# Two-layer trunk with windowed attention, Fourier mixing and gated merges

A Trainium2 kernel in Tile, and a series of changes to it. Each change is traced through the code, then its result is given.

The kernel runs two layers over three 512-token chunks, one of a prompt and two of a sample, with tokens on the free axis and 128 features on the partitions. Most fp32 matmuls are made of three `F32R` products of high and low parts; the two sample chunks share a seven-product block scheme in `Pair`. Python generators emit the code: `run` steps a main generator and interleaves a second one at a given start and rate, so these numbers fix the code order between them. SBUF tiles come mostly from tag `act` (45 slots) and tag `scr` (16 slots), PSUM tiles from `mm`, `sc`, `o` and `misc`, and results between stages pass through DRAM tiles such as `GU`, `U`, `FX` and `PL`. Tile derives the waits that the data needs from the accesses in code order, DRAM tiles included.

## The inputs

The reference program's inputs, by name, type and shape:

~~~text
x_prompt: float32 [1, 512, 1024]
x_sample: float32 [1, 1024, 1024]
p_prompt: float32 [2, 1, 512, 256]
p_sample: float32 [2, 1, 1024, 256]
ln1: float32 [2, 1024]
w_in: float32 [2, 1024, 4352]
sink: float32 [2, 8]
w_fmix: float32 [2, 4, 128, 128]
w_ao: float32 [2, 512, 1024]
w_fo: float32 [2, 512, 1024]
w_out: float32 [2, 1024, 1024]
w_pe: float32 [2, 256, 1024]
ln_pg: float32 [2, 1024]
w_pg: float32 [2, 1024, 1024]
ln_f: float32 [1024]
~~~

## The kernel

This version passes the check below.

~~~python
import math
from contextlib import ExitStack
import numpy as np
import concourse.bass as bass
import concourse.tile as tile
from concourse import mybir
from concourse._compat import with_exitstack
F32 = mybir.dt.float32
F32R = mybir.dt.float32r
I32 = mybir.dt.int32
AF = mybir.ActivationFunctionType
ALU = mybir.AluOpType
PSUM = bass.MemoryType.PSUM
DRAM = bass.MemoryType.DRAM
P = 128
D = 1024
KD = D // P
DEPTH = 2
T = 512
SEQS = ((0, 512, (0,)), (1, 1024, (1, 2)))
CHUNK_SEQ = (0, 1, 1)
CHUNK_POS = (0, 0, 512)
NCH = 3
EPS = 1e-6
MT_K, MT_V, MT_Q, MT_GA, MT_U, MT_GF, MT_G = 0, 1, 2, 6, 10, 14, 18
NMT = 34
PAIR = (1, 2)
BUFS = dict(act=45, scr=16, tiny=12, stat=20)
PS_BUFS = dict(mm=3, sc=2, o=1, misc=2)
@with_exitstack
def trunk(ctx: ExitStack, tc: tile.TileContext, x, p, w_in, w_af, w_out, w_pe, w_pg, w_fm,
          ln, sink, rope, ident, mask, dftc, tab0, tab1, alt, y):
    nc = tc.nc
    V, S, G, PE, SY = nc.vector, nc.scalar, nc.gpsimd, nc.tensor, nc.sync
    cpool = ctx.enter_context(tc.tile_pool(name="const", bufs=1))
    sb = ctx.enter_context(tc.tile_pool(name="sb", bufs=1))
    ps = ctx.enter_context(tc.tile_pool(name="ps", bufs=1, space=PSUM))
    dr = ctx.enter_context(tc.tile_pool(name="dr", bufs=1, space=DRAM))
    count, turn = [0], [0]
    def nm(s):
        count[0] += 1
        return f"{s}{count[0]}"
    def sbt(shape, dt, tag, bufs=None):
        return sb.tile(shape, dt, tag=tag, name=nm(tag), bufs=bufs or BUFS[tag])
    def scr():
        return sbt([P, T], F32, "scr")
    def big(shape, dt=F32):
        return sbt(shape, dt, "act")
    def pst(tag):
        return ps.tile([P, T], F32, tag=tag, name=nm(tag), bufs=PS_BUFS[tag])
    def any_ps():
        turn[0] += 1
        return pst(("mm", "sc", "mm", "sc", "mm", "o")[turn[0] % 6])
    def mm_ps():
        return pst("mm")
    def dram(shape, name):
        return dr.tile(shape, F32, tag=name, name=name)
    def f(t):
        return t.bitcast(F32)
    def hi_lo(hi, lo, src, lo_eng):
        S.copy(hi, src)
        lo_eng.tensor_tensor(lo, src, f(hi), op=ALU.subtract)
    def halves(src, lo_eng):
        t = big([P, 2, T], F32R)
        hi_lo(t[:, 0, :], t[:, 1, :], src, lo_eng)
        return t
    def mm3_steps(out, ws, xs, each):
        n = len(ws)
        for i, ((wh, wl), (xh, xl)) in enumerate(zip(ws, xs)):
            PE.matmul(out, wh, xh, start=i == 0, stop=False)
            PE.matmul(out, wh, xl, start=False, stop=False)
            PE.matmul(out, wl, xh, start=False, stop=i == n - 1)
            if (i + 1) % each == 0 and i + 1 < n:
                yield
    def mm3(out, ws, xs):
        for _ in mm3_steps(out, ws, xs, len(ws)):
            pass
    def const(src, shape, name):
        t = cpool.tile(shape, F32, tag=name, name=name)
        SY.dma_start(t, src)
        return t
    ln_sb = const(ln, [P, 5, KD], "ln_sb")
    mean_sb = cpool.tile([P, 1], F32, tag="mean_sb", name="mean_sb")
    V.memset(mean_sb, 1.0 / D)
    ident_sb = cpool.tile([P, P], F32, tag="ident_sb", name="ident_sb")
    mask_sb = cpool.tile([P, 3 * P], F32, tag="mask_sb", name="mask_sb")
    sink_sb = cpool.tile([P, DEPTH, 8], F32, tag="sink_sb", name="sink_sb")
    nsink_sb = cpool.tile([P, DEPTH, 8], F32, tag="nsink_sb", name="nsink_sb")
    dftc_sb = cpool.tile([P, 2, 2, P], F32R, tag="dftc_sb", name="dftc_sb")
    alt_sb = cpool.tile([P, 2], F32R, tag="alt_sb", name="alt_sb")
    def late_constants():
        SY.dma_start(mask_sb, mask)
        SY.dma_start(sink_sb, sink.partition_broadcast(P))
        V.tensor_scalar_mul(nsink_sb, sink_sb, -1.0)
        raw = big([P, 2, P])
        SY.dma_start(raw, dftc)
        hi_lo(dftc_sb[:, :, 0, :], dftc_sb[:, :, 1, :], raw, V)
        raw = big([P, 2])
        SY.dma_start(raw, alt)
        V.tensor_copy(alt_sb, raw)
    H = [dram([KD, P, T], f"h{c}") for c in range(NCH)]
    Q = [dram([P, 8, T], f"q{c}") for c in range(NCH)]
    K = [dram([P, 2, 2, s[1]], f"k{s[0]}") for s in SEQS]
    VV = [dram([s[1] // P, P, 2 * P], f"v{s[0]}") for s in SEQS]
    U = [dram([4, P, s[1]], f"u{s[0]}") for s in SEQS]
    GU = [dram([8, P, T], f"gu{c}") for c in range(NCH)]
    GT = [dram([2 * KD, P, T], f"gt{c}") for c in range(NCH)]
    FX = [dram([P, 8, T], f"fx{c}") for c in range(NCH)]
    CW = dram([P, 2, 2, 4 * P], "cw")
    TAB = [dram([P, 4, 2, s[1] // 512, s[1] // 4], f"tab{s[0]}") for s in SEQS]
    PL = [[dram([KD, P, T], f"pl{l}{c}") for c in range(NCH)] for l in range(DEPTH)]
    class Weights:
        def __init__(self, sources, engs):
            self.sources, self.engs, self.raw, self.w, self.at = sources, engs, {}, {}, 0
        def load(self, i):
            if i < len(self.sources):
                self.raw[i] = big([P, KD, P])
                for r in (slice(0, 4), slice(4, 8)):
                    SY.dma_start(self.raw[i][:, r], self.sources[i][:, r])
        def split(self, i):
            if i < len(self.sources):
                self.w[i] = []
                for r, eng in zip((slice(0, 4), slice(4, 8)), self.engs):
                    t = big([P, 2, 4, P], F32R)
                    hi_lo(t[:, 0], t[:, 1], self.raw[i][:, r], eng)
                    self.w[i] += [(t[:, 0, k, :], t[:, 1, k, :]) for k in range(4)]
        def start(self):
            self.load(0)
            self.load(1)
            self.split(0)
        def get(self):
            i = self.at
            self.at += 1
            self.load(i + 2)
            self.split(i + 1)
            return self.w.pop(i)
    class Pair:
        ORDER = ("A11", "S2", "S1", "S3", "A12", "A22", "S4")
        def __init__(self, sources):
            self.sources, self.a, self.w = sources, {}, {}
        def load(self, p):
            if 2 * p < len(self.sources):
                r0, r1 = big([P, KD, P]), big([P, KD, P])
                SY.dma_start(r0, self.sources[2 * p])
                SY.dma_start(r1, self.sources[2 * p + 1])
                self.a[p] = dict(A11=r0[:, :4], A12=r0[:, 4:], A21=r1[:, :4], A22=r1[:, 4:])
        def prepare(self, n):
            for b in range(len(self.w), min(n + 1, 7 * (len(self.sources) // 2))):
                p, i = divmod(b, 7)
                a, name = self.a[p], self.ORDER[i]
                if name == "S2":
                    a["S1"], a["S2"] = sbt([P, 4, P], F32, "scr"), sbt([P, 4, P], F32, "scr")
                    G.tensor_tensor(a["S1"], a["A21"], a["A22"], op=ALU.add)
                    G.tensor_tensor(a["S2"], a["S1"], a["A11"], op=ALU.subtract)
                elif name == "S3":
                    a["S3"] = sbt([P, 4, P], F32, "scr")
                    G.tensor_tensor(a["S3"], a["A11"], a["A21"], op=ALU.subtract)
                elif name == "S4":
                    a["S4"] = a["S2"]
                    G.tensor_tensor(a["S4"], a["A12"], a["S2"], op=ALU.subtract)
                t = big([P, 2, 4, P], F32R)
                hi_lo(t[:, 0], t[:, 1], a[name], V if i % 2 else G)
                self.w[b] = [(t[:, 0, k, :], t[:, 1, k, :]) for k in range(4)]
        def steps(self, p, x, finish, lead):
            a, b, c = pst("mm"), pst("mm"), pst("mm")
            def product(i, bank, xs, first):
                if i == 2:
                    self.load(p + 1)
                self.prepare(7 * p + i + lead)
                for k, ((wh, wl), (xh, xl)) in enumerate(zip(self.w[7 * p + i], x[xs])):
                    for n, (w, v) in enumerate(((wh, xh), (wh, xl), (wl, xh))):
                        PE.matmul(bank, w, v, start=first and k == 0 and n == 0, stop=k == 3 and n == 2,
                                  skip_group_check=True)
                    if k == 1:
                        yield
            yield from product(0, a, "B11", True)
            s1 = scr()
            S.copy(s1, a)
            yield
            yield from product(1, b, "T2", True)
            q = scr()
            V.tensor_tensor(q, b, s1, op=ALU.add)
            yield
            yield from product(2, c, "T1", True)
            yield
            yield from product(3, b, "T3", False)
            v = scr()
            V.tensor_tensor(v, b, s1, op=ALU.add)
            yield
            yield from product(4, a, "B21", False)
            finish(0, 0, a, False)
            V.tensor_tensor(v, c, v, op=ALU.add)
            finish(1, 1, v, True)
            yield
            yield from product(5, b, "T4", False)
            V.tensor_tensor(s1, b, s1, op=ALU.add)
            finish(1, 0, s1, True)
            yield
            yield from product(6, c, "B22", False)
            V.tensor_tensor(q, c, q, op=ALU.add)
            finish(0, 1, q, True)
            yield
    late = []
    def after(n, fn):
        late.append([n, fn])
    def tick():
        due = [e for e in late if e[0] <= 1]
        late[:] = [e for e in late if e[0] > 1]
        for e in late:
            e[0] -= 1
        for _, fn in due:
            fn()
    def split(h, gain, k):
        t = big([P, 2, T], F32R)
        g = ln_sb[:, gain, k : k + 1]
        S.activation(t[:, 0, :], h, AF.Copy, scale=g)
        V.scalar_tensor_tensor(t[:, 1, :], h, g, f(t[:, 0, :]), op0=ALU.mult, op1=ALU.subtract)
        return t[:, 0, :], t[:, 1, :]
    class Norm:
        def __init__(self):
            self.acc = None
        def add(self, h, eng=G):
            if self.acc is None:
                self.acc = scr()
                S.activation(self.acc, h, AF.Square)
            else:
                sq = scr()
                S.activation(sq, h, AF.Square)
                eng.tensor_tensor(self.acc, self.acc, sq, op=ALU.add)
        def stats(self):
            st = pst("misc")
            for j in range(4):
                PE.matmul(st[:, j : j + 1], self.acc[:, j * P : (j + 1) * P], mean_sb, start=True, stop=True)
            v, r, z = (sbt([P, 4], F32, "tiny") for _ in range(3))
            V.tensor_scalar(v, st[:, 0:4], EPS, None, op0=ALU.add)
            V.tensor_scalar(r.bitcast(I32), v.bitcast(I32), 1, None, op0=ALU.arith_shift_right)
            V.tensor_scalar(r.bitcast(I32), r.bitcast(I32), -1.0, float(0x5F3759DF), op0=ALU.mult, op1=ALU.add)
            for _ in range(3):
                V.scalar_tensor_tensor(z, r, -0.5, r, op0=ALU.mult, op1=ALU.mult)
                V.tensor_tensor(z, z, v, op=ALU.mult)
                V.scalar_tensor_tensor(r, z, 1.5, r, op0=ALU.add, op1=ALU.mult)
            self.r = r
        def scale(self):
            rb_ps, r = pst("misc"), self.r
            for j in range(4):
                PE.transpose(rb_ps[:, j * P : (j + 1) * P], r[:, j : j + 1].to_broadcast([P, P]), ident_sb)
            rb = scr()
            V.tensor_copy(rb, rb_ps)
            return rb
    def normed(h, k, gain, rb):
        V.scalar_tensor_tensor(h, h, ln_sb[:, gain, k : k + 1], rb, op0=ALU.mult, op1=ALU.mult)
    def two(t):
        return t[:, 0, :], t[:, 1, :]
    def pair_parts(x, b11, b12, b21, b22):
        t1, t2 = scr(), scr()
        x["B11"].append(two(halves(b11, V)))
        G.tensor_tensor(t1, b12, b11, op=ALU.subtract)
        G.tensor_tensor(t2, b22, t1, op=ALU.subtract)
        x["T2"].append(two(halves(t2, V)))
        x["T1"].append(two(halves(t1, V)))
        G.tensor_tensor(b12, b22, b12, op=ALU.subtract)
        x["T3"].append(two(halves(b12, V)))
        x["B21"].append(two(halves(b21, V)))
        G.tensor_tensor(b21, b21, t2, op=ALU.subtract)
        x["T4"].append(two(halves(b21, V)))
        x["B22"].append(two(halves(b22, V)))
    def pair_normed(x, gain, rbs, tile, rows):
        for k in rows:
            hs = [[tile(i, kk) for i in range(2)] for kk in (k, k + 4)]
            for j in range(2):
                for i in range(2):
                    normed(hs[j][i], k + 4 * j, gain, rbs[i])
            yield
            pair_parts(x, hs[0][0], hs[0][1], hs[1][0], hs[1][1])
            yield
    class Projection:
        def __init__(self, l, chunks):
            self.rope = {}
            for i in range(2):
                for c in chunks:
                    self.rope[c, i] = big([P, 2, T])
                    at = slice(CHUNK_POS[c], CHUNK_POS[c] + T)
                    SY.dma_start(self.rope[c, i], rope[i, :, :, at].rearrange("i p t -> p i t"))
        def roped(self, out, c, i):
            a, b = scr(), scr()
            V.tensor_tensor(a, out, self.rope[c, i][:, 0, :], op=ALU.mult)
            V.stream_shuffle(b, out, [j ^ 8 if i else j ^ 1 for j in range(32)])
            G.tensor_tensor(b, b, self.rope[c, i][:, 1, :], op=ALU.mult)
            V.tensor_tensor(a, a, b, op=ALU.add)
            return halves(a, V)
        def transposed(self, a, c):
            s, pos = CHUNK_SEQ[c], CHUNK_POS[c]
            tp = pst("misc")
            for j in range(4):
                PE.transpose(tp[:, j * P : (j + 1) * P], a[:, j * P : (j + 1) * P], ident_sb)
            t = big([P, 4, 4, 64], F32R)
            tv = tp.rearrange("p (j h d) -> p j h d", j=4, h=2)
            S.copy(t[:, :, 0:4:3, :], tv)
            V.tensor_tensor(t[:, :, 1:3, :], tv, f(t[:, :, 0:4:3, :]), op=ALU.subtract)
            SY.dma_start(VV[s][pos // P : pos // P + 4].rearrange("j p d -> p j d"),
                         f(t).rearrange("p j h d -> p j (h d)"))
        def finish(self, m, c, out, in_sbuf):
            s, pos = CHUNK_SEQ[c], CHUNK_POS[c]
            def copied():
                if in_sbuf:
                    return out
                a = scr()
                S.copy(a, out)
                return a
            if m == MT_K:
                t = self.roped(out, c, 0)
                for r in (0, 64):
                    for kv in range(2):
                        SY.dma_start(K[s][r : r + 64, kv, :, pos : pos + T], f(t)[64 * kv : 64 * kv + 64])
            elif m == MT_V:
                a = copied()
                after(1, lambda: self.transposed(a, c))
            elif m < MT_GA:
                t = self.roped(out, c, 1) if m == MT_Q else halves(out, V)
                for i in range(2):
                    r = 64 * i + 16 * (m - MT_Q)
                    SY.dma_start(Q[c][r : r + 16].rearrange("d h t -> (d h) t"), f(t)[:, i, :])
            elif MT_U <= m < MT_GF:
                SY.dma_start(U[s][m - MT_U, :, pos : pos + T], copied())
            elif m < MT_G:
                b = scr()
                S.activation(b, out, AF.Tanh, scale=0.5)
                V.scalar_tensor_tensor(b, b, 1.0, out, op0=ALU.add, op1=ALU.mult)
                SY.dma_start(GU[c][m - MT_GA if m < MT_U else 4 + m - MT_GF], b)
            else:
                a = out if in_sbuf else scr()
                S.activation(a, out, AF.Tanh, scale=0.5)
                SY.dma_start(GT[c][m - MT_G], a)
    def first_prompt(parts):
        us, n = [], Norm()
        for k in range(0, KD, 2):
            us.append(big([P, 2, T]))
            SY.dma_start(us[-1], x[0, k : k + 2].rearrange("k p t -> p k t"))
        yield
        for k in range(KD):
            n.add(us[k // 2][:, k % 2, :], V)
            yield
        n.stats()
        yield
        yield from prompt_normed(parts, 0, n, us)
    def prompt_normed(parts, l, n, hs):
        rb = n.scale()
        yield
        for k in range(KD):
            h = hs[k // 2][:, k % 2, :]
            normed(h, k, l, rb)
            parts.append(two(halves(h, V)))
            yield
    def project_prompt(l, parts, ws):
        p = Projection(l, (0,))
        for m in range(NMT):
            w, out = ws.get(), mm_ps()
            yield from mm3_steps(out, w, parts, 2)
            tick()
            p.finish(m, 0, out, False)
            yield
    def project_pair(l, x, ws):
        p = Projection(l, PAIR)
        for m in range(0, NMT, 2):
            for _ in ws.steps(m // 2, x, lambda i, j, out, sb: p.finish(m + i, PAIR[j], out, sb),
                              4 if m < MT_GA else 2):
                tick()
                yield
    def mixed(c, tiles, parts):
        for k in tiles:
            t = scr()
            SY.dma_start(t, FX[c][:, k, :])
            yield
            parts[c].append(two(halves(t, V)))
    def merge(l, chunks, parts, ws, bank, groups):
        last = l == DEPTH - 1
        merged = {c: [] for c in chunks}
        outs = {c: [] for c in chunks}
        for m in range(KD):
            w = ws.get()
            for c in chunks:
                ga, gf = scr(), scr()
                SY.dma_start(ga, GT[c][2 * m])
                SY.dma_start(gf, GT[c][2 * m + 1])
                ao, fo = bank(), bank()
                mm3(ao, w[:4], parts[c][:4])
                yield
                mm3(fo, w[4:], parts[c][4:])
                V.scalar_tensor_tensor(ga, ga, 1.0, ao, op0=ALU.add, op1=ALU.mult)
                V.scalar_tensor_tensor(gf, gf, 1.0, fo, op0=ALU.add, op1=ALU.mult)
                if len(chunks) == 1:
                    G.tensor_tensor(gf, ga, gf, op=ALU.add)
                    outs[c].append(two(halves(gf, V)))
                else:
                    if m % 2 == 0:
                        merged[c].append(big([P, 2, T]))
                    G.tensor_tensor(merged[c][-1][:, m % 2, :], ga, gf, op=ALU.add)
                yield
        if len(chunks) > 1:
            for c in chunks:
                outs[c] = [two(halves(merged[c][k // 2][:, k % 2, :], V)) for k in range(KD)]
        hs, norm, rb = {c: [] for c in chunks}, {c: Norm() for c in chunks}, {}
        for m in range(KD):
            w = ws.get()
            for c in chunks:
                out = bank()
                old = scr()
                SY.dma_start(old, x[c, m] if l == 0 else H[c][m])
                yield from mm3_steps(out, w, outs[c], 4)
                if m % 2 == 0:
                    hs[c].append(big([P, 2, T]))
                h = hs[c][-1][:, m % 2, :]
                V.scalar_tensor_tensor(h, out, 0.25, old, op0=ALU.mult, op1=ALU.add)
                norm[c].add(h)
                yield
        parts = {c: [split(hs[c][k // 2][:, k % 2, :], 2 + l, k) for k in range(KD)] for c in chunks}
        norm2, norm = norm, {c: Norm() for c in chunks}
        def finish(m, c, out):
            if m == 0:
                rb[c] = norm2[c].scale()
            pl, a = scr(), scr()
            SY.dma_start(pl, PL[l][c][m])
            V.tensor_tensor(a, out, rb[c], op=ALU.mult)
            S.activation(a, a, AF.Tanh, scale=0.5)
            V.scalar_tensor_tensor(a, a, 1.0, pl, op0=ALU.add, op1=ALU.mult)
            h = hs[c][m // 2][:, m % 2, :]
            V.scalar_tensor_tensor(h, a, 0.5, h, op0=ALU.mult, op1=ALU.add)
            norm[c].add(h, V if m > 3 else G)
            if not last:
                SY.dma_start(H[c][m], h)
        def result(c):
            norm[c].stats()
            r = norm[c].scale()
            for m in range(KD):
                o, h, g = scr(), hs[c][m // 2][:, m % 2, :], ln_sb[:, 4, m : m + 1]
                if m % 3 == 2:
                    S.activation(h, h, AF.Copy, scale=g)
                    G.tensor_tensor(o, h, r, op=ALU.mult)
                else:
                    V.scalar_tensor_tensor(o, h, g, r, op0=ALU.mult, op1=ALU.mult)
                SY.dma_start(y[c, m], o)
        for group in groups:
            for m in range(KD):
                w = ws.get()
                for c in group:
                    out = bank()
                    yield from mm3_steps(out, w, parts[c], 4)
                    tick()
                    if m == 0:
                        norm2[c].stats()
                        after(min(2, len(group)), lambda c=c, out=out: finish(0, c, out))
                    else:
                        finish(m, c, out)
                    yield
            if last:
                for c in group:
                    result(c)
        done.append((hs, norm))
    def embed(l):
        def load(c):
            raw = big([P, 2, T])
            SY.dma_start(raw, p[l, c].rearrange("k p t -> p k t"))
            return raw
        ws, raws = {}, []
        for k in range(2):
            raws.append(big([P, 2, T]))
            SY.dma_start(raws[-1], w_pe[l, k].rearrange("p (i d) -> p i d", i=2))
        raw = load(0)
        yield
        yield
        for k in range(2):
            for i in range(2):
                ws[k, i] = halves(raws[k][:, i, :], G)
        yield
        for c in range(NCH):
            ts = [halves(raw[:, k, :], V) for k in range(2)]
            parts = [(t[:, 0, :], t[:, 1, :]) for t in ts]
            yield
            for m in range(KD):
                if m == 4 and c + 1 < NCH:
                    raw = load(c + 1)
                o = slice(m % 4 * P, m % 4 * P + P)
                out = pst("mm")
                mm3(out, [(ws[k, m // 4][:, 0, o], ws[k, m // 4][:, 1, o]) for k in range(2)], parts)
                a = scr()
                S.copy(a, out)
                SY.dma_start(PL[l][c][m], a)
                yield
    def attention(l, chunks, slim):
        units = [(c, b, kv) for c in chunks for b in range(4) for kv in range(2)]
        blocks = {}
        lo, up = slice(0, 64), slice(64, 128)
        def window(c, b):
            qb, n_blocks = CHUNK_POS[c] // P + b, SEQS[CHUNK_SEQ[c]][1] // P
            return qb, max(qb - 1, 0), min(qb + 2, n_blocks)
        def load(u):
            c, b, kv = units[u]
            s, (qb, k0, k1) = CHUNK_SEQ[c], window(c, b)
            if kv == 0:
                blocks[c, b] = {}
            q = sbt([P, 4, P], F32R, "scr")
            SY.dma_start(f(q), Q[c][:, 4 * kv : 4 * kv + 4, b * P : (b + 1) * P])
            kw = big([P, 2, (k1 - k0) * P], F32R)
            SY.dma_start(f(kw), K[s][:, kv, :, k0 * P : k1 * P])
            blocks[c, b][kv] = dict(kw=kw, q=q)
            if kv == 0:
                vw = big([P, k1 - k0, 2 * P], F32R)
                SY.dma_start(f(vw), VV[s][k0:k1].rearrange("j p d -> p j d"))
                blocks[c, b]["vw"] = vw
        def scores(u):
            c, b, kv = units[u]
            qb, k0, k1 = window(c, b)
            W = (k1 - k0) * P
            msk = mask_sb[:, (k0 - qb + 1) * P : (k1 - qb + 1) * P]
            q, kw = blocks[c, b][kv]["q"], blocks[c, b][kv]["kw"]
            mx, nmx, rs, es, rd = (sbt([P, 4], F32, "stat") for _ in range(5))
            probs = []
            for i in range(4):
                head = 4 * kv + i
                sc = pst("sc")
                for j in range(2):
                    PE.matmul(sc[:, :W], q[:, i, :], kw[:, j, :], start=j == 0, stop=j == 1)
                if i % 2 == 0:
                    t = big([P, 2, W])
                pr, e = t[:, i % 2, :], slice(i, i + 1)
                probs.append(pr)
                V.tensor_tensor_reduce(out=pr, in0=sc[:, :W], in1=msk, scale=1.0, scalar=-3.0e38,
                                       op0=ALU.add, op1=ALU.max, accum_out=mx[:, e])
                V.scalar_tensor_tensor(nmx[:, e], mx[:, e], -0.125, nsink_sb[:, l, head : head + 1],
                                       op0=ALU.mult, op1=ALU.min)
                S.activation(pr, pr, AF.Exp, bias=nmx[:, e], scale=0.125, accum_out=rs[:, e])
                if i % 2:
                    yield
            V.tensor_tensor(es, sink_sb[:, l, 4 * kv : 4 * kv + 4], nmx, op=ALU.add)
            S.activation(es, es, AF.Exp)
            V.tensor_tensor(rd, rs, es, op=ALU.add)
            V.reciprocal(rd, rd)
            for i, pr in enumerate(probs):
                S.activation(pr, pr, AF.Copy, scale=rd[:, i : i + 1])
            blocks[c, b][kv]["probs"] = probs
        def values(u):
            c, b, kv = units[u]
            _, k0, k1 = window(c, b)
            nk, vw, probs = k1 - k0, blocks[c, b]["vw"], blocks[c, b][kv]["probs"]
            o = pst("o")
            if kv == 0:
                gate, a2 = scr(), scr()
                SY.dma_start(gate.rearrange("p (i t) -> p i t", i=4),
                             GU[c][0:4, :, b * P : (b + 1) * P].rearrange("i p t -> p i t"))
                blocks[c, b].update(gate=gate, a2=a2)
            gate, a2 = blocks[c, b]["gate"], blocks[c, b]["a2"]
            ts = []
            for kt in range(nk + 1):
                if kt < nk:
                    tp = pst("misc")
                    for i in range(4):
                        PE.transpose(tp[:, i * P : (i + 1) * P], probs[i][:, kt * P : (kt + 1) * P], ident_sb)
                    ts.append(halves(tp, V))
                    yield
                if kt:
                    for j in range(2):
                        PE.matmul(o, vw[:, kt - 1, kv * P : (kv + 1) * P], ts[kt - 1][:, j, :],
                                  start=kt == 1 and j == 0, stop=kt == nk and j == 1)
                    yield
            yield
            a, (main, rest) = scr(), ((lo, up), (up, lo))[kv]
            S.copy(a[main, :], o[rest, :])
            V.tensor_tensor(a2[main, :], o[main, :], a[main, :], op=ALU.add)
            if kv == 1:
                yield
                G.tensor_tensor(a2, a2, gate, op=ALU.mult)
                SY.dma_start(FX[c][:, 0:4, b * P : (b + 1) * P], a2.rearrange("p (i t) -> p i t", i=4))
        load(0)
        yield
        if slim:
            for u in range(len(units)):
                yield from scores(u)
                if u + 1 < len(units):
                    load(u + 1)
                for _ in range(4):
                    yield
                yield from values(u)
            return
        for u in range(len(units)):
            if u + 1 < len(units):
                load(u + 1)
            yield from scores(u)
            if u:
                yield from values(u - 1)
        yield
        yield from values(len(units) - 1)
    def fourier(l, s):
        n_tok, chunks = SEQS[s][1], SEQS[s][2]
        half, quart = n_tok // 2, n_tok // 4
        n = n_tok // 512
        norm, tabs = 1.0 / math.sqrt(n_tok * P), (tab0, tab1)
        def load(g):
            u = big([P, n_tok])
            SY.dma_start(u, U[s][g])
            return u
        def fold(u):
            uf = big([P, 2, half])
            G.tensor_tensor(uf[:, 0, 1:half], u[:, 1:half], u[:, n_tok - 1 : half : -1], op=ALU.add)
            V.tensor_tensor(uf[:, 1, 1:half], u[:, 1:half], u[:, n_tok - 1 : half : -1], op=ALU.subtract)
            V.tensor_copy(uf[:, 0, 0:1], u[:, 0:1])
            V.memset(uf[:, 1, 0:1], 0.0)
            us = []
            for i in range(2):
                t = big([P, 2, half], F32R)
                hi_lo(t[:, 0, :], t[:, 1, :], uf[:, i, :], V)
                us.append((t[:, 0, :], t[:, 1, :]))
            um = sbt([P, 2, 2], F32R, "tiny")
            S.copy(um[:, 0, :], u[:, half : half + 2])
            V.tensor_tensor(um[:, 1, :], u[:, half : half + 2], f(um[:, 0, :]), op=ALU.subtract)
            return us, um
        cw = [big([P, 2, 4 * P], F32R) for _ in range(2)]
        if s == 0:
            wraw = big([P, 4 * P])
            SY.dma_start(wraw.rearrange("p (g d) -> p g d", g=4), w_fm[l])
        else:
            for i in range(2):
                SY.dma_start(f(cw[i]), CW[:, i])
        u = load(0)
        if s == 0:
            t = big([P, 4, 2, n, quart], F32R)
            tab = [t[:, i] for i in range(4)]
        else:
            tab = [big([P, 2, n, quart], F32R) for _ in range(4)]
        if l == 0:
            raws = [big([P, 2, n, quart]) for _ in range(2)]
            for i, raw in enumerate(raws):
                SY.dma_start(raw, tabs[s][:, 2 * i : 2 * i + 2])
        else:
            for i in range(4):
                SY.dma_start(f(tab[i]), TAB[s][:, i])
        yield
        yield
        folded = fold(u)
        if s == 0:
            wt = halves(wraw, V)
            for i in range(2):
                pm = pst("misc")
                mm3(pm, [(dftc_sb[:, i, 0, :], dftc_sb[:, i, 1, :])], [(wt[:, 0, :], wt[:, 1, :])])
                hi_lo(cw[i][:, 0, :], cw[i][:, 1, :], pm, V)
                SY.dma_start(CW[:, i], f(cw[i]))
                yield
        if l == 0:
            for i in range(4):
                hi_lo(tab[i][:, 0], tab[i][:, 1], raws[i // 2][:, i % 2], G)
                SY.dma_start(TAB[s][:, i], f(tab[i]))
        yield
        for g in range(4):
            gs = slice(g * P, (g + 1) * P)
            us, um = folded
            if g < 3:
                u = load(g + 1)
            ab = []
            for i in range(2):
                a = scr()[:, : 2 * n * P]
                for par in range(2):
                    pm = pst(("misc", "o", "misc")[(2 * i + par) % 3])
                    for t in range(n):
                        j, lo = 2 * t * P, 2 * t * P + par
                        uh, ul = (z[:, lo : lo + 2 * P - 1 : 2] for z in us[i])
                        PE.matmul(pm[:, j : j + 2 * P], uh, cw[i][:, :, gs], start=True, stop=False)
                        PE.matmul(pm[:, j : j + P], ul, cw[i][:, 0, gs], start=False, stop=True)
                    pv = pm[:, : 2 * n * P].rearrange("p (t h d) -> p t h d", t=n, h=2)
                    av = a[:, par * n * P : (par + 1) * n * P].rearrange("p (t d) -> p t d", t=n)
                    S.copy(av, pv[:, :, 1])
                    V.tensor_tensor(av, av, pv[:, :, 0], op=ALU.add)
                yield
                t = big([P, 2, 2 * n * P], F32R)
                hi_lo(t[:, 0, :], t[:, 1, :], a, V)
                ab.append(t)
                yield
            pm = pst("o")
            mm3(pm[:, 0:2], [(cw[0][:, 0, gs], cw[0][:, 1, gs])], [(um[:, 0, :], um[:, 1, :])])
            am = sbt([P, 2], F32, "tiny")
            V.tensor_scalar_mul(am[:, 0:1], pm[:, 0:1], norm)
            V.tensor_scalar_mul(am[:, 1:2], pm[:, 0:1], -norm)
            yield
            gus = []
            for c in chunks:
                gus.append(scr())
                SY.dma_start(gus[-1], GU[c][4 + g])
            if g < 3:
                folded = fold(u)
            yield
            acc = [pst("sc"), pst("sc"), pst("misc"), pst("misc")]
            for i in range(4):
                a, par = ab[i // 2], i % 2
                wx = [(a[:, 0, (par * n + t) * P :][:, :P], a[:, 1, (par * n + t) * P :][:, :P]) for t in range(n)]
                mm3(acc[i][:, :quart], wx, [(tab[i][:, 0, t, :], tab[i][:, 1, t, :]) for t in range(n)])
                if i == 0:
                    for t in range(n):
                        for j in range(2):
                            PE.matmul(acc[0][:, quart : quart + 2], wx[t][j], alt_sb,
                                      start=t == 0 and j == 0, stop=t == n - 1 and j == 1)
                yield
            po_sb = big([P, 3, quart + 1])
            pe_sb, s1, s2 = (po_sb[:, i, :] for i in range(3))
            qo_sb = big([P, 3, quart])
            qe_sb, t1, t2 = (qo_sb[:, i, :] for i in range(3))
            S.activation(pe_sb[:, 0:quart:2], acc[0][:, 0:quart:2], AF.Identity, bias=am[:, 0:1])
            S.activation(pe_sb[:, quart:], acc[0][:, quart : quart + 1], AF.Identity, bias=am[:, 0:1], scale=norm)
            S.activation(pe_sb[:, 1::2], acc[0][:, 1:quart:2], AF.Identity, bias=am[:, 1:2])
            S.copy(qe_sb, acc[2][:, :quart])
            V.tensor_tensor(s1[:, :quart], pe_sb[:, :quart], acc[1][:, :quart], op=ALU.add)
            V.tensor_tensor(s2[:, :quart], pe_sb[:, :quart], acc[1][:, :quart], op=ALU.subtract)
            V.tensor_copy(s1[:, quart:], pe_sb[:, quart:])
            V.tensor_tensor(t1, qe_sb, acc[3][:, :quart], op=ALU.add)
            V.tensor_tensor(t2, qe_sb, acc[3][:, :quart], op=ALU.subtract)
            o = big([P, n_tok])
            V.tensor_copy(o[:, 0:1], s1[:, 0:1])
            V.tensor_tensor(o[:, 1 : quart + 1], s1[:, 1:], t1, op=ALU.subtract)
            G.tensor_tensor(o[:, 3 * quart :], s1[:, quart:0:-1], t1[:, ::-1], op=ALU.add)
            V.tensor_tensor(o[:, quart + 1 : half], s2[:, quart - 1 : 0 : -1], t2[:, quart - 2 :: -1], op=ALU.add)
            V.tensor_copy(o[:, half : half + 1], s2[:, 0:1])
            G.tensor_tensor(o[:, half + 1 : 3 * quart], s2[:, 1:quart], t2[:, : quart - 1], op=ALU.subtract)
            yield
            for i, c in enumerate(chunks):
                gu = gus[i]
                oc = o[:, i * T : (i + 1) * T]
                G.tensor_tensor(gu, gu, oc, op=ALU.mult)
                SY.dma_start(FX[c][:, 4 + g, :], gu)
            yield
    def chain(*gens):
        for g in gens:
            yield from g
    def run(main, others):
        n, due = 0, 0.0
        aux, start, rate = others.pop(0) if others else (iter(()), 0, 0.0)
        for _ in main:
            n += 1
            if others and n == others[0][1]:
                for _ in aux:
                    pass
                aux, start, rate = others.pop(0)
            if n >= start:
                due += rate
                while due >= 1.0:
                    due -= 1.0
                    next(aux, None)
        for _ in aux:
            pass
    done = []
    def first_pair(xs):
        us, ns = {}, [Norm(), Norm()]
        for k in range(0, KD, 2):
            for i, c in enumerate(PAIR):
                u = big([P, 2, T])
                SY.dma_start(u, x[c, k : k + 2].rearrange("k p t -> p k t"))
                us[i, k], us[i, k + 1] = u[:, 0, :], u[:, 1, :]
        yield
        for k in range(KD):
            for i in range(2):
                ns[i].add(us[i, k], V if (k + i) % 2 else G)
            yield
        yield from pair_scaled(xs, 0, ns, lambda i, k: us[i, k])
    def pair_scaled(xs, l, ns, tile):
        for n in ns:
            n.stats()
        yield
        rbs.extend(n.scale() for n in ns)
        yield
        tiles.append(tile)
    def pair_made(xs, l):
        yield from pair_normed(xs, l, rbs, tiles[-1], range(3))
    def streams(l):
        last = l == DEPTH - 1
        tail = [w_af[l, m] for m in range(KD)] + [w_out[l, m] for m in range(KD)]
        gate = [w_pg[l, m] for m in range(KD)]
        return tail + gate + tail + (gate + gate if last else gate)
    def w_ins(l):
        return [w_in[l, m] for m in range(NMT)]
    SY.dma_start(ident_sb, ident)
    parts, tiles, rbs = [], [], []
    first = first_prompt(parts)
    run(embed(0), [(first, 1, 0.7)])
    late_constants()
    ws = Weights(w_ins(0), (G, V))
    ws.start()
    for l in range(DEPTH):
        last = l == DEPTH - 1
        xs = {n: [] for n in ("B11", "T2", "T1", "T3", "B21", "T4", "B22")}
        rbs.clear()
        if l == 0:
            make = first_pair(xs)
        else:
            make = pair_scaled(xs, l, [norm[c] for c in PAIR], lambda i, k: hs[PAIR[i]][k // 2][:, k % 2, :])
        run(project_prompt(l, parts, ws), [
            (make, 2, 0.35),
            (chain(attention(l, (0,), False), fourier(l, 0), pair_made(xs, l)), 4 * MT_U, 1.8),
        ])
        for _ in pair_normed(xs, l, rbs, tiles[-1], range(3, 4)):
            pass
        pairs = Pair(w_ins(l))
        pairs.load(0)
        pairs.prepare(3)
        ws = Weights(streams(l) + ([] if last else w_ins(l + 1)), (G, G))
        fx = {c: [] for c in range(NCH)}
        run(project_pair(l, xs, pairs), [
            (attention(l, PAIR, True), 14 * 5, 1.4),
        ])
        ws.start()
        for _ in mixed(0, range(8), fx):
            pass
        run(merge(l, (0,), fx, ws, mm_ps, ((0,),)), [
            (chain(fourier(l, 1), mixed(1, range(8), fx), mixed(2, range(8), fx)), 1, 1.4),
        ])
        hs, norm = done.pop()
        parts = []
        aux = []
        if not last:
            norm[0].stats()
            aux = [(prompt_normed(parts, l + 1, norm[0], hs[0]), 2 * 2 * KD, 0.4)]
            run(embed(l + 1), [])
        run(merge(l, PAIR, fx, ws, any_ps, ((1,), (2,)) if last else (PAIR,)), aux)
        hs, norm = done.pop()
def _constants():
    f32 = np.float32
    inv = (f32(500000.0) ** (-np.arange(0, 16, 2, dtype=f32) / f32(16))).astype(f32)
    ang = np.arange(1024, dtype=f32)[:, None] * inv[None, :]
    cos, sin = np.cos(ang.astype(np.float64)).T, np.sin(ang.astype(np.float64)).T
    rope = np.zeros((2, 2, P, 1024), np.float64)
    rope[:, 0] = 1.0
    for r in range(16):
        sign = 1.0 if r % 2 else -1.0
        for rows, j in (((r, 64 + r), 0), (slice(8 * r, 8 * r + 8), 1)):
            rope[j, 0, rows], rope[j, 1, rows] = cos[r // 2], sign * sin[r // 2]
    i = np.arange(P)
    mask = np.zeros((P, 3, P), f32)
    mask[:, 0] = np.where(i[None, :] >= i[:, None], 0.0, -1e30)
    mask[:, 2] = np.where(i[None, :] <= i[:, None], 0.0, -1e30)
    def cs(a, n, scale):
        a = a % n
        w = 2.0 * np.pi * a / n
        c = np.where((4 * a) % n == 0, np.round(np.cos(w)), np.cos(w))
        s = np.where((4 * a) % n == 0, np.round(np.sin(w)), np.sin(w))
        return c * scale, s * scale
    dftc = np.stack(cs(np.outer(i, i), P, 1.0), 1).astype(f32)
    def table(n_tok):
        n, quart = n_tok // 512, n_tok // 4
        out = np.zeros((P, 4, n, quart), np.float64)
        scale = 1.0 / math.sqrt(n_tok * P)
        for par in range(2):
            for t in range(n):
                j = 2 * (t * P + i) + par
                out[:, par, t] = cs(np.outer(j, np.arange(quart)), n_tok, scale)[0]
                out[:, 2 + par, t] = cs(np.outer(j, np.arange(1, quart + 1)), n_tok, scale)[1]
        return out.astype(f32)
    alt = np.stack([np.where(i % 2 == 0, 1.0, -1.0), np.zeros(P)], 1)
    return dict(
        rope=rope.astype(f32), ident=np.eye(P, dtype=f32), mask=mask.reshape(P, 3 * P), dftc=dftc,
        tab0=table(512), tab1=table(1024), alt=alt.astype(f32),
    )
def _columns():
    heads = [h for i in range(4) for h in (i, 4 + i)]
    perm = np.concatenate([np.arange(h * 64, h * 64 + 64) for h in heads])
    q, k, v, ga, uf, gf, mga, mgf = (int(z) for z in np.cumsum([0, 512, 128, 128, 512, 512, 512, 1024]))
    r = np.arange
    order = np.concatenate([np.arange(16).reshape(2, 8).T.ravel(), np.arange(16, 64)])
    k_cols = np.concatenate([k + order, k + 64 + order])
    q_cols = q + (order[:, None] + 64 * r(8)[None, :]).ravel()
    cols = [k_cols, v + r(128), q_cols, ga + perm, uf + r(512), gf + r(512)]
    for m in range(8):
        cols += [mga + m * 128 + r(128), mgf + m * 128 + r(128)]
    return np.concatenate(cols), perm
def kernel(**inputs):
    import concourse.bacc as bacc
    from concourse.bass_utils import run_bass_kernel_spmd
    a = {k: np.asarray(v) for k, v in inputs.items()}
    cols, perm = _columns()
    def chunks(prompt, sample):
        t = np.concatenate([prompt, sample], axis=-2)
        t = t.reshape(*t.shape[:-2], NCH, T, t.shape[-1] // P, P)
        return np.ascontiguousarray(np.moveaxis(t, -3, -1))
    def tiles(w):
        d, k, m = w.shape
        return np.ascontiguousarray(w.reshape(d, k // P, P, m // P, P).transpose(0, 3, 2, 1, 4))
    arrays = dict(
        x=chunks(a["x_prompt"][0], a["x_sample"][0]),
        p=chunks(a["p_prompt"][:, 0], a["p_sample"][:, 0]),
        w_in=tiles(a["w_in"][:, :, cols]),
        w_af=tiles(np.concatenate([a["w_ao"][:, perm], a["w_fo"]], axis=1)),
        w_out=tiles(a["w_out"]), w_pe=a["w_pe"].reshape(DEPTH, 2, P, D), w_pg=tiles(a["w_pg"]),
        w_fm=np.ascontiguousarray(a["w_fmix"].transpose(0, 2, 1, 3)),
        ln=np.ascontiguousarray(np.stack([a["ln1"][0], a["ln1"][1], a["ln_pg"][0], a["ln_pg"][1], a["ln_f"]])
                                .reshape(5, KD, P).transpose(2, 0, 1)),
        sink=a["sink"],
        **_constants(),
    )
    nc = bacc.Bacc("TRN2", target_bir_lowering=False, num_devices=1, dynamic_dma_scratch_size=256)
    args = {}
    for name, v in arrays.items():
        args[name] = nc.dram_tensor(f"in_{name}", v.shape, mybir.dt.from_np(v.dtype), kind="ExternalInput").ap()
    args["y"] = nc.dram_tensor("out_y", (NCH, KD, P, T), F32, kind="ExternalOutput").ap()
    with tile.TileContext(nc) as tc:
        trunk(tc, **args)
    r = run_bass_kernel_spmd(nc, [{f"in_{k}": v for k, v in arrays.items()}], core_ids=[0])
    out = np.asarray(r.results[0]["out_y"])
    out = np.ascontiguousarray(np.moveaxis(out, -1, 1)).reshape(NCH * T, D)
    return out[None, :T], out[None, T:]
~~~

## The check

Each version is built for the chip and then run in the instruction-level simulator with its race detector on. The run must end, and the outputs must be finite and agree with the reference within bounds. A version can fail by a data race (a PSUM bank conflict among them), a semaphore race, a deadlock, NaN or inf, wrong values, a read of memory that it has not written, or a refusal by the build. The simulator fills memory that was never written with NaN and refuses most reads of bytes that still belong to an earlier tile. Tile gives a tile its slot at its first write; tiles of one tag take their slots in the order in which the code first writes them, while other ready work may be reordered; a deadlock over slots is found when the kernel is built.

## Change 1, to the kernel above

~~~diff
--- before.py
+++ after.py
@@ -543,12 +543,11 @@
             _, k0, k1 = window(c, b)
             nk, vw, probs = k1 - k0, blocks[c, b]["vw"], blocks[c, b][kv]["probs"]
             o = pst("o")
-            if kv == 0:
-                gate, a2 = scr(), scr()
+            blocks[c, b][kv]["o"] = o
+            if kv == 1:
+                gate = scr()
                 SY.dma_start(gate.rearrange("p (i t) -> p i t", i=4),
                              GU[c][0:4, :, b * P : (b + 1) * P].rearrange("i p t -> p i t"))
-                blocks[c, b].update(gate=gate, a2=a2)
-            gate, a2 = blocks[c, b]["gate"], blocks[c, b]["a2"]
             ts = []
             for kt in range(nk + 1):
                 if kt < nk:
@@ -563,11 +562,15 @@
                                   start=kt == 1 and j == 0, stop=kt == nk and j == 1)
                     yield
             yield
-            a, (main, rest) = scr(), ((lo, up), (up, lo))[kv]
-            S.copy(a[main, :], o[rest, :])
-            V.tensor_tensor(a2[main, :], o[main, :], a[main, :], op=ALU.add)
             if kv == 1:
                 yield
+                o = [blocks[c, b][i]["o"] for i in range(2)]
+                a, a2 = scr(), scr()
+                lo, up = slice(0, 64), slice(64, 128)
+                S.copy(a[lo, :], o[0][up, :])
+                S.copy(a[up, :], o[1][lo, :])
+                V.tensor_tensor(a2[lo, :], o[0][lo, :], a[lo, :], op=ALU.add)
+                V.tensor_tensor(a2[up, :], o[1][up, :], a[up, :], op=ALU.add)
                 G.tensor_tensor(a2, a2, gate, op=ALU.mult)
                 SY.dma_start(FX[c][:, 0:4, b * P : (b + 1) * P], a2.rearrange("p (i t) -> p i t", i=4))
         load(0)
@@ -613,41 +616,29 @@
             S.copy(um[:, 0, :], u[:, half : half + 2])
             V.tensor_tensor(um[:, 1, :], u[:, half : half + 2], f(um[:, 0, :]), op=ALU.subtract)
             return us, um
-        cw = [big([P, 2, 4 * P], F32R) for _ in range(2)]
-        if s == 0:
-            wraw = big([P, 4 * P])
-            SY.dma_start(wraw.rearrange("p (g d) -> p g d", g=4), w_fm[l])
-        else:
+        wraw = big([P, 4 * P])
+        SY.dma_start(wraw.rearrange("p (g d) -> p g d", g=4), w_fm[l])
+        u = load(0)
+        raws = [big([P, 2, n, quart]) for _ in range(2)]
+        for i, raw in enumerate(raws):
+            SY.dma_start(raw, tabs[s][:, 2 * i : 2 * i + 2])
+        yield
+        yield
+        wt = halves(wraw, V)
+        folded = fold(u)
+        yield
+        cw = []
+        for i in range(2):
+            pm = pst("misc")
+            mm3(pm, [(dftc_sb[:, i, 0, :], dftc_sb[:, i, 1, :])], [(wt[:, 0, :], wt[:, 1, :])])
+            cw.append(halves(pm, V))
+            yield
+        tab = []
+        for raw in raws:
             for i in range(2):
-                SY.dma_start(f(cw[i]), CW[:, i])
-        u = load(0)
-        if s == 0:
-            t = big([P, 4, 2, n, quart], F32R)
-            tab = [t[:, i] for i in range(4)]
-        else:
-            tab = [big([P, 2, n, quart], F32R) for _ in range(4)]
-        if l == 0:
-            raws = [big([P, 2, n, quart]) for _ in range(2)]
-            for i, raw in enumerate(raws):
-                SY.dma_start(raw, tabs[s][:, 2 * i : 2 * i + 2])
-        else:
-            for i in range(4):
-                SY.dma_start(f(tab[i]), TAB[s][:, i])
-        yield
-        yield
-        folded = fold(u)
-        if s == 0:
-            wt = halves(wraw, V)
-            for i in range(2):
-                pm = pst("misc")
-                mm3(pm, [(dftc_sb[:, i, 0, :], dftc_sb[:, i, 1, :])], [(wt[:, 0, :], wt[:, 1, :])])
-                hi_lo(cw[i][:, 0, :], cw[i][:, 1, :], pm, V)
-                SY.dma_start(CW[:, i], f(cw[i]))
-                yield
-        if l == 0:
-            for i in range(4):
-                hi_lo(tab[i][:, 0], tab[i][:, 1], raws[i // 2][:, i % 2], G)
-                SY.dma_start(TAB[s][:, i], f(tab[i]))
+                t = big([P, 2, n, quart], F32R)
+                hi_lo(t[:, 0], t[:, 1], raw[:, i], G)
+                tab.append(t)
         yield
         for g in range(4):
             gs = slice(g * P, (g + 1) * P)
@@ -658,7 +649,7 @@
             for i in range(2):
                 a = scr()[:, : 2 * n * P]
                 for par in range(2):
-                    pm = pst(("misc", "o", "misc")[(2 * i + par) % 3])
+                    pm = pst("misc")
                     for t in range(n):
                         j, lo = 2 * t * P, 2 * t * P + par
                         uh, ul = (z[:, lo : lo + 2 * P - 1 : 2] for z in us[i])
@@ -673,7 +664,7 @@
                 hi_lo(t[:, 0, :], t[:, 1, :], a, V)
                 ab.append(t)
                 yield
-            pm = pst("o")
+            pm = pst("misc")
             mm3(pm[:, 0:2], [(cw[0][:, 0, gs], cw[0][:, 1, gs])], [(um[:, 0, :], um[:, 1, :])])
             am = sbt([P, 2], F32, "tiny")
             V.tensor_scalar_mul(am[:, 0:1], pm[:, 0:1], norm)
~~~

The change makes `values` combine both halves in the `kv == 1` pass, and makes `fourier` rebuild `cw` and `tab` from inputs each time, with its `o` tiles moved to `misc`. Two things are to be checked: whether the `kv == 0` tile `o` can stay live until those late reads under `PS_BUFS`, and whether `raws`, `wt`, `cw` and `tab` fit the `act` slots.

`PS_BUFS` gives tag `o` one slot. In the `kv == 1` pass the new tile's first write, the matmul at `kt == 1` and `j == 0`, waits for every access to the `kv == 0` tile. Two are printed after it: `S.copy(a[lo, :], o[0][up, :])` and `V.tensor_tensor(a2[lo, :], o[0][lo, :], a[lo, :], op=ALU.add)`. They read only finished sums and `a[lo, :]`, and as first writes of `a` and `a2` they need two `scr` slots. Nothing they read comes from the waiting matmul, no `scr` tile written before them in the code does either, and the kernel above also holds `gate`, `a` and `a2` at this point. So they are ready work, run ahead of it, and free the slot.

No tile here exceeds the 4 KiB of a [P, 2, T] `act` tile. Beside `fourier(l, 0)` stand 8 `parts`, 8 pair tiles and 6 of `Weights`; beside `fourier(l, 1)` stand 8 of `fx`, 8 of `outs` and 6 of `Weights`: 22 each. Set-up takes at most 14: `wraw`, `u`, 2 `raws`, `wt`, `uf`, 2 `us`, 2 `cw`, 4 `tab`. A group takes at most 17: 2 `cw`, 4 `tab`, 4 `us`, `u`, `uf`, 2 `ab`, `po_sb`, `qo_sb`, `o`. The peak is 39 of 45 slots.

Verdict: it passes the check.

Result: the version passed the check.

## Change 2, to the kernel above

~~~diff
--- before.py
+++ after.py
@@ -108,7 +108,7 @@
     FX = [dram([P, 8, T], f"fx{c}") for c in range(NCH)]
     CW = dram([P, 2, 2, 4 * P], "cw")
     TAB = [dram([P, 4, 2, s[1] // 512, s[1] // 4], f"tab{s[0]}") for s in SEQS]
-    PL = [[dram([KD, P, T], f"pl{l}{c}") for c in range(NCH)] for l in range(DEPTH)]
+    PL = [dram([KD, P, T], f"pl{c}") for c in range(NCH)]
     class Weights:
         def __init__(self, sources, engs):
             self.sources, self.engs, self.raw, self.w, self.at = sources, engs, {}, {}, 0
@@ -419,7 +419,7 @@
             if m == 0:
                 rb[c] = norm2[c].scale()
             pl, a = scr(), scr()
-            SY.dma_start(pl, PL[l][c][m])
+            SY.dma_start(pl, PL[c][m])
             V.tensor_tensor(a, out, rb[c], op=ALU.mult)
             S.activation(a, a, AF.Tanh, scale=0.5)
             V.scalar_tensor_tensor(a, a, 1.0, pl, op0=ALU.add, op1=ALU.mult)
@@ -484,7 +484,7 @@
                 mm3(out, [(ws[k, m // 4][:, 0, o], ws[k, m // 4][:, 1, o]) for k in range(2)], parts)
                 a = scr()
                 S.copy(a, out)
-                SY.dma_start(PL[l][c][m], a)
+                SY.dma_start(PL[c][m], a)
                 yield
     def attention(l, chunks, slim):
         units = [(c, b, kv) for c in chunks for b in range(4) for kv in range(2)]
~~~

The change replaces the per-layer `PL` buffers with one buffer per chunk that both layers write and read. Two things are to be checked: whether every layer-0 read of `PL[0]` in `finish` is ordered before the `embed(l + 1)` write of the same rows, and whether `PL[1]` and `PL[2]` still hold layer-0 values when `merge(l, PAIR, ...)` reads them.

`run(embed(0), ...)` writes every `PL[c][m]` with layer-0 products. At `l == 0`, `run(merge(l, (0,), ...))` emits all eight reads of `PL[0]` and is drained before `run(embed(l + 1), [])` begins. Each `embed` store to `PL[0][m]` therefore follows its layer-0 read in the code, and Tile holds the store until that load is done. Chunk 0 gets the right rows in both layers.

For chunks 1 and 2 the code order up to the end of the `l == 0` turn is: `embed(0)` stores, then `embed(l + 1)` stores, then `merge(l, PAIR, ...)` loads. `embed(1)` runs `for c in range(NCH)`, so it replaces all 16 rows of `PL[1]` and `PL[2]` with products of `p[1, c]` and `w_pe[1, k]`. Tile orders each load after the latest write, so there is no race: `SY.dma_start(pl, PL[c][m])` steadily fetches layer-1 rows.

`finish` multiplies the layer-0 gate by those rows and adds the product to `h`, which goes to `H` and into layer 1. The second output, the sample, is wrong, while the prompt never reads these chunks and stays correct.

Verdict: it gives wrong values.

Result: the version gave wrong values.

~~~text
output 0 (1, 512, 1024): relative error 2.871e-05 (under 2e-2 is asked for); farthest at (0, 236, 994): 9.811500549316406 for 9.814967155456543
output 1 (1, 1024, 1024): relative error 1.457e-01 (under 2e-2 is asked for); farthest at (0, 130, 138): -6.594400882720947 for -16.566238403320312
~~~

## Change 3, to the kernel above

~~~diff
--- before.py
+++ after.py
@@ -790,7 +790,7 @@
             make = pair_scaled(xs, l, [norm[c] for c in PAIR], lambda i, k: hs[PAIR[i]][k // 2][:, k % 2, :])
         run(project_prompt(l, parts, ws), [
             (make, 2, 0.35),
-            (chain(attention(l, (0,), False), fourier(l, 0), pair_made(xs, l)), 4 * MT_U, 1.8),
+            (chain(attention(l, (0,), False), fourier(l, 0), pair_made(xs, l)), 4 * MT_U - 12, 1.7),
         ])
         for _ in pair_normed(xs, l, rbs, tiles[-1], range(3, 4)):
             pass
~~~

The change starts the chain of `attention`, `fourier` and `pair_made` twelve yields earlier within `project_prompt` and lowers its rate from 1.8 to 1.7. Two things are to be checked: whether `finish` has written `GU[0][0:4]` before the first `values` call issues its `gate` load, and whether `U[0][g]` and `GU[0][4 + g]` are written before `fourier(l, 0)` loads them.

`project_prompt` yields four times per `m`, with `p.finish` just before the fourth, so the chain's new start, 28, comes after `m = 6`. `GU[0]` rows 0 to 3 are stored by `m = 6` to `m = 9`; only row 0 exists then. In `attention` the first `gate` load lies in the sixth step: one step for `load(0)`, two for `scores(0)`, two more reach the last yield of `scores(1)`, and the next enters `values(0)`.

`make` leaves `due` at 0.1 (26 additions of 0.35). Adding 1.7 per main yield gives 1 step at `n = 28`, 2 at 29, 2 at 30 and 1 at 31. The sixth step thus falls at `n = 31`, while `finish` for `m = 7` is called only before yield 32. The load of `GU[c][0:4, :, b * P : (b + 1) * P]` is emitted with rows 1, 2 and 3 unwritten; Tile makes the later stores wait for it. Three quarters of `gate` is unwritten memory.

`fourier(l, 0)` starts after the 70 yields of `attention`, at `n = 69`, past the `U` stores (`n = 56`); its first `GU[0][4 + g]` load, at `n = 75`, follows all of those stores.

Verdict: it produces NaN or inf.

Result: the version produced NaN or inf.

~~~text
NonfiniteError: gu0_88 has 49152 nan elements, 75%
~~~

## Change 4, to the kernel above

~~~diff
--- before.py
+++ after.py
@@ -484,7 +484,7 @@
                 mm3(out, [(ws[k, m // 4][:, 0, o], ws[k, m // 4][:, 1, o]) for k in range(2)], parts)
                 a = scr()
                 S.copy(a, out)
-                SY.dma_start(PL[l][c][m], a)
+                S.dma_start(PL[l][c][m], a)
                 yield
     def attention(l, chunks, slim):
         units = [(c, b, kv) for c in chunks for b in range(4) for kv in range(2)]
@@ -594,12 +594,14 @@
         half, quart = n_tok // 2, n_tok // 4
         n = n_tok // 512
         norm, tabs = 1.0 / math.sqrt(n_tok * P), (tab0, tab1)
+        def tile(shape, dt=F32):
+            return sbt(shape, dt, "scr" if s == 0 else "act")
         def load(g):
-            u = big([P, n_tok])
+            u = tile([P, n_tok])
             SY.dma_start(u, U[s][g])
             return u
         def fold(u):
-            uf = big([P, 2, half])
+            uf = tile([P, 2, half])
             G.tensor_tensor(uf[:, 0, 1:half], u[:, 1:half], u[:, n_tok - 1 : half : -1], op=ALU.add)
             V.tensor_tensor(uf[:, 1, 1:half], u[:, 1:half], u[:, n_tok - 1 : half : -1], op=ALU.subtract)
             V.tensor_copy(uf[:, 0, 0:1], u[:, 0:1])
~~~

The change issues the `PL` stores of `embed` from the scalar queue, and takes `u` and `uf` of `fourier(l, 0)` from the `scr` tag instead of `act`. Two things are to be checked: whether each `PL[l][c][m]` store has landed before `finish` loads it through `SY`, and whether the 16 `scr` slots suffice while `u` is held from `load` to `fold`.

Each store `S.dma_start(PL[l][c][m], a)` covers one [P, T] row, and `SY.dma_start(pl, PL[l][c][m])` loads exactly that row. The two now leave from different queues. The Trainium skill, in "DMA: Bandwidth & Descriptors", says that no queue orders dependent DMAs and that only the full completion count shows that data has landed. `PL` rows lie in Tile tiles, `embed(0)` is drained before the layer loop and `embed(1)` within its first turn, so every store precedes its load in the code. Tile makes each load wait for the store's semaphore, whichever queue issued it.

For `s == 0`, `u` has 512 fp32 and `uf` has 2 x 256, so each fills one 2 KiB `scr` slot. Within a group turn, `u = load(g + 1)` is held until `fold(u)`, five steps later. Written meanwhile are two `a` tiles, one of `gus` and then `uf`; the two `rbs` stay throughout. That makes 7. At rate 1.8, five steps span at most three main yields, hence at most one `finish` with one `scr` tile: 8 of 16 slots. For `s == 1` the tag is still `act`.

Verdict: it passes the check.

Result: the version passed the check.
